# A change to a kernel

A Trainium2 kernel in Tile. Each change is traced through the code before it is run; then its result is given, and at the end why.

## The inputs

From the reference program:

~~~python
D_MODEL = 1024
BATCH = 1
SEQ = 256
DEPTH = 1
N_MIXERS = 3
GRID_W = 64
DEEPNORM_ALPHA = (2 * DEPTH) ** 0.25
DEEPNORM_BETA = (8 * DEPTH) ** -0.25
LN_EPS = 1e-5
GLA_HEADS = 4
GLA_KEY_DIM = D_MODEL // 2
GLA_VAL_DIM = D_MODEL
GLA_HEAD_K = GLA_KEY_DIM // GLA_HEADS
GLA_HEAD_V = GLA_VAL_DIM // GLA_HEADS
GLA_GATE_RANK = 16
GLA_TAU = 16.0
GLA_CHUNK = 64
GLA_NORM_EPS = 1e-6
GLA_IN_WIDTH = 2 * GLA_KEY_DIM + 2 * GLA_VAL_DIM + 2 * GLA_GATE_RANK
HYENA_ORDER = 2
HYENA_POS_EMB = 33
HYENA_FILTER_HIDDEN = 64
HYENA_DECAY_TARGET = 1e-2
HYENA_FAST_DECAY = 0.3
HYENA_SLOW_DECAY = 1.5
HYENA_WINDOW_SHIFT = 0.05
HYENA_FILTER_INIT = 0.05
NA_HEAD_DIM = 32
NA_HEADS = D_MODEL // NA_HEAD_DIM
NA_WIN_ROWS = 8
NA_WIN_COLS = 16
NA_QUERY_COLS = 16
NA_BAND_COLS = NA_WIN_COLS + NA_QUERY_COLS
N_EXPERTS = 32
TOP_K = 4
MOE_D_FF = D_MODEL
SWIGLU_ALPHA = 1.702
SWIGLU_LIMIT = 7.0
N_GLA_LAYERS = len(range(0, DEPTH, N_MIXERS))
N_NA_LAYERS = len(range(2, DEPTH, N_MIXERS))
~~~

The reference program's inputs, by name, type and shape:

~~~text
x: float32 [1, 256, 1024]
ln1_g: float32 [1, 1024]
ln1_b: float32 [1, 1024]
ln2_g: float32 [1, 1024]
ln2_b: float32 [1, 1024]
gla_w_in: float32 [1, 1024, 3104]
gla_gate_w2: float32 [1, 2, 16, 512]
gla_gate_b: float32 [1, 2, 512]
gla_norm_g: float32 [1, 256]
gla_w_out: float32 [1, 1024, 1024]
hy_w_in: float32 [0, 1024, 3072]
hy_b_in: float32 [0, 3072]
hy_conv_w: float32 [0, 3, 3072]
hy_conv_b: float32 [0, 3072]
hy_ffn_w1: float32 [0, 33, 64]
hy_ffn_b1: float32 [0, 64]
hy_sin_freq: float32 [0, 2, 64]
hy_ffn_w2: float32 [0, 64, 64]
hy_ffn_b2: float32 [0, 64]
hy_ffn_w3: float32 [0, 64, 4096]
hy_filt_bias: float32 [0, 2, 1024]
hy_w_out: float32 [0, 1024, 1024]
hy_b_out: float32 [0, 1024]
na_w_in: float32 [0, 1024, 3072]
na_b_in: float32 [0, 3072]
na_rpb: float32 [0, 32, 15, 31]
na_w_out: float32 [0, 1024, 1024]
na_b_out: float32 [0, 1024]
moe_router_w: float32 [1, 1024, 32]
moe_router_b: float32 [1, 32]
moe_w_gu: float32 [1, 32, 1024, 2048]
moe_b_gu: float32 [1, 32, 2048]
moe_w_down: float32 [1, 32, 1024, 1024]
moe_b_down: float32 [1, 32, 1024]
~~~

## The kernel

This version passes the check below.

~~~python
import concourse.bass as bass
import concourse.tile as tile
from concourse import mybir
from concourse._compat import with_exitstack
F32 = mybir.dt.float32
BF = mybir.dt.bfloat16
F32R = mybir.dt.float32r
I32 = mybir.dt.int32
U32 = mybir.dt.uint32
U8 = mybir.dt.uint8
AF = mybir.ActivationFunctionType
OP = mybir.AluOpType
AX = mybir.AxisListType
L, D, P = 256, 1024, 128
H, DK, DV = 4, 128, 256
NE, TOPK, CAP = 32, 4, 64
WIN = 3104
ALPHA = 2.0 ** 0.25
NSLOT = 23
NCH = 12
@with_exitstack
def encoder_kernel(ctx, tc, x, ln1_g, ln1_b, ln2_g, ln2_b, w_in, gate_w2, gate_b, norm_g, w_out,
                   router_w, router_b, w_gu, b_gu, w_down, b_down, out):
    nc = tc.nc
    dve, act, pe, pool, sync = nc.vector, nc.scalar, nc.tensor, nc.gpsimd, nc.sync
    ring = ctx.enter_context(tc.tile_pool(name="ring", bufs=1))
    fixed = ctx.enter_context(tc.tile_pool(name="fixed", bufs=1))
    work = ctx.enter_context(tc.tile_pool(name="work", bufs=2))
    psum = ctx.enter_context(tc.tile_pool(name="psum", bufs=1, space=bass.MemoryType.PSUM))
    dpool = ctx.enter_context(tc.tile_pool(name="dpool", bufs=1, space=bass.MemoryType.DRAM))
    ctx.enter_context(tc.manual_schedule())
    def slot(i, name, shape=(P, 2048), dt=F32):
        return ring.tile(list(shape), dt, name=name, tag=f"s{i}")
    def keep(shape, name, dt=F32, tag=None):
        return fixed.tile(list(shape), dt, name=name, **({"tag": tag} if tag else {}))
    def bank(i, name, shape=(P, 512), dt=F32):
        return psum.tile(list(shape), dt, name=name, tag=f"b{i}")
    def dram(t, off, ap):
        return bass.AP(tensor=t.tensor, offset=t.offset + off, ap=ap)
    def mm(o, l, r, start, stop):
        pe.matmul(o, l, r, start=start, stop=stop, skip_group_check=True)
    def mm3(o, lh, ll, rh, rl, start, stop):
        mm(o, lh, rh, start, False)
        mm(o, lh, rl, False, False)
        mm(o, ll, rh, False, stop)
    def cleave(src, hi, lo, eng):
        act.activation(hi, src, AF.Copy)
        eng.tensor_sub(lo, src, hi.bitcast(F32))
    def cleave_w(src, sh, sl, name, eng):
        hi, lo = (slot(i, name + p, (P, 2, 1024), F32R) for i, p in ((sh, "h"), (sl, "l")))
        cleave(src, hi, lo, eng)
        return hi, lo
    def copy(i, o, a):
        if i:
            act.activation(o, a, AF.Copy)
        else:
            dve.tensor_copy(o, a)
    order = [3, 18, 20, 6, 11, 7, 9, 4, 19, 13, 14, 21, 22, 2, 15, 5, 17, 12, 8, 16, 10, 1, 0]
    chunks = {}
    nload = [0]
    def weight(s, name, e, c, last=False):
        if last and c >= 8:
            t = slot(s, name, (P, 4, 512))
            h, j = divmod(c - 8, 2)
            n = 1 + (c == 11)
            for i in range(n):
                m = 4 // n
                sync.dma_start(t[:, i * m:(i + 1) * m, :],
                               dram(w_down, e * D * D + (j * 4 + i * m) * P * D + h * 512,
                                    [[D, P], [P * D, m], [1, 512]]))
            return t
        if c < 8:
            t = slot(s, name, (P, 2 * D))
            src = dram(w_gu, 0, [[2 * D, P], [1, 2 * D]])
            o = c * P * 2 * D
            big = D * 2 * D
        else:
            t = slot(s, name, (P, 2, D))
            src = dram(w_down, 0, [[D, P], [P * D, 2], [1, D]])
            o = (c - 8) * 2 * P * D
            big = D * D
        src = bass.AP(tensor=src.tensor, offset=src.offset + o + e * big, ap=[list(a) for a in src.ap])
        sync.dma_start(t, src)
        return t
    def next_slot():
        order.append(order.pop(0))
        return order[-1]
    late = {}
    def load_next():
        i = nload[0]
        if i == NCH * (NE - 5) and "ln2" not in late:
            if "rows" in late:
                late["ln2"] = slot(order.pop(0), "ln2", (P, 2, D))
                return
            late["rows"] = rows = slot(order.pop(0), "rows", (2, D))
            act.dma_start(rows[0:1], dram(ln2_g, 0, [[D, 1], [1, D]]))
            act.dma_start(rows[1:2], dram(ln2_b, 0, [[D, 1], [1, D]]))
        elif i < NCH * NE:
            chunks[i] = weight(next_slot(), f"w{i}", i // NCH, i % NCH, i // NCH == NE - 1)
            nload[0] += 1
    xs = slot(0, "xs", (P, 2, D))
    for t in range(2):
        for c in range(2):
            sync.dma_start(xs[:, t, c * 512:(c + 1) * 512], dram(x, t * P * D + c * 512, [[D, P], [1, 512]]))
    mis = slot(1, "mis")
    wgl = mis[:, 0:256].rearrange("p (k c) -> p k c", k=8)
    rw = mis[:, 256:512].rearrange("p (k c) -> p k c", k=8)
    ngb = mis[:, 768:1024]
    glow = mis[:33, 1024:1280]
    rbb = mis[:, 1536:1568]
    sum10 = mis[:, 1632:1696]
    lnT = keep((P, 16), "lnT")
    lnr = mis[:16, 1712:1840]
    sync.dma_start(wgl, dram(w_in, 3072, [[WIN, P], [P * WIN, 8], [1, 32]]))
    wgf = keep((P, 256), "wgf")
    wg = wgf.rearrange("p (k c) -> p k c", k=8)
    gT = wgf[:NE, :]
    c10 = keep((P, 2 * NE), "c10")
    sg = keep((P, 3, D), "sg", tag="xp")
    w2p = sg[:33, 2, :].rearrange("p (d c) -> p d c", d=2)
    pool.memset(w2p, 0.0)
    pool.memset(glow[32:33], 1.0)
    for d in range(2):
        act.dma_start(w2p[d * 16:(d + 1) * 16, d, :], dram(gate_w2, d * 16 * 512, [[512, 16], [1, 512]]))
    act.dma_start(w2p[32:33], dram(gate_b, 0, [[1024, 1], [512, 2], [1, 512]]))
    def load_in(ss, col, name):
        ts = []
        for c in range(4):
            t = slot(ss[c], f"{name}{c}", (P, 2, 1024))
            sync.dma_start(t, dram(w_in, 2 * c * P * WIN + col, [[WIN, P], [P * WIN, 2], [1, 1024]]))
            ts.append(t)
        return ts
    wqk = load_in((2, 3, 4, 5), 0, "wqk")
    sync.dma_start(ngb, dram(norm_g, 0, [[0, P], [1, DV]]))
    sync.dma_start(rw, dram(router_w, 0, [[NE, P], [P * NE, 8], [1, NE]]))
    sync.dma_start(rbb, dram(router_b, 0, [[0, P], [1, NE]]))
    sync.dma_start(lnr[0:8], dram(ln1_g, 0, [[P, 8], [1, P]]))
    sync.dma_start(lnr[8:16], dram(ln1_b, 0, [[P, 8], [1, P]]))
    wv = load_in((6, 7, 8, 9), 1024, "wv")
    ints = slot(19, "ints", (P, 10, P), I32)
    ji, jp, xor = (ints[:, i, :] for i in range(3))
    pool.iota(ji, pattern=[[1, P]], base=0, channel_multiplier=0)
    pool.iota(jp, pattern=[[0, P]], base=0, channel_multiplier=1)
    ident = keep((P, P), "ident")
    dve.tensor_tensor(ident, ji, jp, op=OP.is_equal)
    dve.tensor_tensor(xor, ji, jp, op=OP.bitwise_xor)
    alphai = work.tile([P, P], F32, name="alphai", tag="w")
    dve.tensor_scalar(alphai, ident, ALPHA, None, op0=OP.mult)
    tri = keep((P, P), "tri", BF)
    dve.tensor_tensor(tri, jp, ji, op=OP.is_lt)
    masks = keep((P, 7, P), "masks", U8, tag="wT")
    for i in range(7):
        mk = ints[:, 3 + i, :]
        dve.tensor_scalar(mk, xor, 1 << i, None, op0=OP.bitwise_and)
        pool.tensor_copy(masks[:, i, :], mk)
    ones = keep((P, P), "ones", BF)
    pool.memset(ones, 1.0)
    onesf = keep((P, P), "onesf")
    pool.memset(onesf, 1.0)
    iota32 = keep((P, NE), "iota32", U32)
    pool.iota(iota32, pattern=[[1, NE]], base=0, channel_multiplier=0)
    slots2 = keep((P, 2, CAP), "slots2")
    pool.iota(slots2, pattern=[[0, 2], [1, CAP]], base=1, channel_multiplier=0,
              allow_small_or_imprecise_dtypes=True)
    sel = keep((96, NE), "sel", BF)
    for r in range(3):
        dve.tensor_copy(sel[r * 32:(r + 1) * 32, :], ident[r * 32:(r + 1) * 32, r * 32:(r + 1) * 32])
    eps = keep((P, 2), "eps")
    pool.memset(eps[:, 0:1], 1e-6)
    pool.memset(eps[:, 1:2], 1e-5)
    dummy = keep((P, 1), "dummy")
    def preload(f):
        act.activation(dummy, eps[:, 0:1], f)
    wgs = slot(21, "wgs", (P, 2, 8, 32), F32R)
    wgs = (wgs[:, 0], wgs[:, 1])
    xT = (slot(10, "xTh", (P, 8, L), F32R), slot(22, "xTl", (P, 8, L), F32R))
    n = 0
    for t in range(2):
        for kk in range(2):
            pb = bank(n % 4, "pxT")
            for k in range(4):
                pe.transpose(pb[:, k * P:(k + 1) * P], xs[:, t, (kk * 4 + k) * P:(kk * 4 + k + 1) * P], ident)
            hi, lo = (v[:, kk * 4:kk * 4 + 4, t * P:(t + 1) * P] for v in xT)
            cleave(pb.rearrange("p (k t) -> p k t", k=4), hi, lo, dve)
            n += 1
            if n == 1:
                cleave(wgl, wgs[0], wgs[1], pool)
    pg = bank(4, "pglow")
    for k in range(8):
        mm3(pg[:32, :L], wgs[0][:, k, :], wgs[1][:, k, :], xT[0][:, k, :], xT[1][:, k, :], k == 0, k == 7)
    dve.tensor_copy(glow[:32], pg[:32, :L])
    wqk[0] = cleave_w(wqk[0], 16, 19, "wqk0", pool)
    A = slot(11, "A", (P, 2, H, L))
    na = slot(12, "na", (P, 4, 512))
    av = A.rearrange("p d (a h) t -> p (d a) (h t)", a=2)
    def gate_logits():
        for i in range(4):
            d, hh = divmod(i, 2)
            pb = bank(i, "plog")
            for h in range(2):
                hd = hh * 2 + h
                mm(pb[:, h * L:(h + 1) * L], w2p[:, d, hd * DK:(hd + 1) * DK], glow, True, True)
            dve.tensor_scalar(av[:, i, :], pb, 0.0, None, op0=OP.min)
            dve.scalar_tensor_tensor(na[:, i, :], av[:, i, :], 2.0, pb, op0=OP.mult, op1=OP.subtract)
        wqk[1] = cleave_w(wqk[1], 17, 2, "wqk1", dve)
        for i in range(4):
            act.activation(na[:, i, :], na[:, i, :], AF.Exp)
            if i == 1:
                wqk[2] = cleave_w(wqk[2], 18, 3, "wqk2", pool)
        wqk[3] = cleave_w(wqk[3], 20, 4, "wqk3", dve)
        for i in range(4):
            act.activation(na[:, i, :], na[:, i, :], AF.Ln, bias=1.0)
            dve.tensor_sub(av[:, i, :], av[:, i, :], na[:, i, :])
        for i in range(4):
            act.activation(av[:, i, :], av[:, i, :], AF.Exp, scale=1.0 / 16.0)
    QT = slot(13, "QT", (P, 2, H, L))
    KT = slot(14, "KT", (P, 2, H, L))
    KQ = slot(15, "KQ", (P, 2, H, L))
    scale = DK ** -0.5
    gate_logits()
    pqk = [bank(4 + h, "pqk") for h in range(H)]
    for c in range(4):
        hi, lo = wqk[c]
        for h in range(H):
            for j in range(2):
                cs = slice(j * 512 + h * DK, j * 512 + (h + 1) * DK)
                for kk in range(2):
                    k = 2 * c + kk
                    mm3(pqk[h][:, j * L:(j + 1) * L], hi[:, kk, cs], lo[:, kk, cs], xT[0][:, k, :], xT[1][:, k, :],
                        j == 0 and k == 0, k == 7)
        if c == 1:
            pt = bank(0, "plnT")
            pe.transpose(pt[:, :16], lnr, ident[:16, :16])
            dve.tensor_copy(lnT, pt[:, :16])
            dve.tensor_mul(wg, rw, lnT[:, 0:8][:, :, None].to_broadcast([P, 8, NE]))
            dve.tensor_reduce(sum10[:, :NE], wg.rearrange("p k e -> p e k"), axis=AX.X, op=OP.add)
            dve.tensor_mul(rw, rw, lnT[:, 8:16][:, :, None].to_broadcast([P, 8, NE]))
            dve.tensor_reduce(sum10[:, NE:], rw.rearrange("p k e -> p e k"), axis=AX.X, op=OP.add)
        if c == 2:
            pt = bank(1, "pc10")
            mm(pt[:, :64], onesf, sum10, True, True)
            dve.tensor_copy(c10, pt[:, :64])
            dve.tensor_add(c10[:, NE:], c10[:, NE:], rbb)
    steps = []
    def step(eng):
        i = len(steps)
        t = slot((16, 5, 17)[i % 3], f"step{i}", (P, 2, 1024), F32R)
        cleave((wv + wog)[i // 2][:, i % 2, :], t[:, 0], t[:, 1], eng)
        steps.append(t)
    wog = []
    step(dve)
    step(dve)
    for h in range(H):
        pb = pqk[h]
        act.activation(KQ[:, 1, h, :], pb[:, :L], AF.Copy, scale=scale)
        act.activation(KQ[:, 0, h, :], pb[:, L:], AF.Copy)
        dve.tensor_copy(KT[:, 0, h, :], pb[:, L:])
        pool.tensor_copy(KT[:, 1, h, :], KQ[:, 0, h, :])
        for j, d in ((0, 1), (1, 0)):
            dve.tensor_mul(QT[:, j, h, :], KQ[:, 1, h, :], A[:, d, h, :])
    step(dve)
    wog = load_in((19, 21, 2, 12), 2048, "wog")
    bg = slot(4, "bg", (96, 2 * D))
    bp = keep((96, 2 * D), "bp", BF)
    for r in range(3):
        sync.dma_start(bg[r * 32:(r + 1) * 32, :], dram(b_gu, 0, [[2 * D, NE], [1, 2 * D]]))
    for _ in range(4):
        load_next()
    bias_rows = [slice(64, 96), slice(32, 64), slice(64, 96)]
    def bias_sub(i):
        q = bias_rows[i]
        pool.tensor_sub(bg[q], bg[q], bp[q])
    def bias_copy(i):
        q = bias_rows[i]
        act.activation(bp[q], bg[q], AF.Copy)
    vob = (0, 1, 6, 7)
    pvo = {}
    def proj(i):
        k = i % 8
        hi, lo = steps[i][:, 0], steps[i][:, 1]
        for b in range(4):
            t, nn = divmod(b, 2)
            cs = slice(nn * 512, (nn + 1) * 512)
            ts = slice(t * P, (t + 1) * P)
            if k == 0:
                pvo[b] = bank(vob[b], "pvo")
            pb = pvo[b]
            mm3(pb, xT[0][:, k, ts], xT[1][:, k, ts], hi[:, cs], lo[:, cs], k == 0, k == 7)
            if i == 7:
                act.activation(vv[0][:, t, cs], pb, AF.Copy)
            elif i == 15:
                sgs = sg[:, t, cs]
                act.activation(sgs, pb, AF.Sigmoid)
                dve.tensor_mul(sgs, sgs, pb)
                pool.tensor_mul(sgs.rearrange("p (h v) -> p h v", h=2),
                                sgs.rearrange("p (h v) -> p h v", h=2),
                                ngb[:, None, :].to_broadcast([P, 2, DV]))
    AT = [keep((P, H, 2, P), f"AT{i}", tag=f"sw{i}") for i in range(2)]
    TT = [A, sg[:, 2, :].rearrange("p (d h m) -> p d h m", d=2, h=H)]
    tts = keep((P, D), "tts", tag="ya")
    off = 0
    for lev in range(2, 8):
        w = 2 * H * (L >> lev)
        TT.append(tts[:, off:off + w].rearrange("p (d h m) -> p d h m", d=2, h=H))
        off += w
    def qview(h, half, b):
        base = QT[:, 0, h, half * P:(half + 1) * P]
        ap = [list(base.ap[0]), [2 * b, P // (2 * b)], [H * L + b, 2]]
        if b > 1:
            ap.append([1, b])
        return bass.AP(tensor=base.tensor, offset=base.offset, ap=ap)
    scb = {}
    def score_level(lev):
        for hh in range(2):
            pb = bank(2 + (2 * (lev + 1) + hh) % 4, "psc")
            scb[lev, hh] = pb
            for h in range(2):
                hd = hh * 2 + h
                for half in range(2):
                    o = pb[:, (h * 2 + half) * P:(h * 2 + half + 1) * P]
                    kk = KQ[:, 0, hd, half * P:(half + 1) * P]
                    mm(o, kk, KQ[:, 1, hd, half * P:(half + 1) * P] if lev < 0 else qview(hd, half, 1 << lev),
                       True, True)
    def score_store(lev):
        for hh in range(2):
            dst = AT[0][:, hh * 2:hh * 2 + 2].rearrange("p h a t -> p (h a) t")
            src = scb[lev, hh].rearrange("p (a t) -> p a t", a=4)
            if lev < 0:
                dve.tensor_copy(dst, src)
            else:
                dve.copy_predicated(dst, masks[:, lev:lev + 1, :].to_broadcast([P, 4, P]), src)
    def advance(lev):
        b = 1 << lev
        tv = TT[lev].rearrange("p d h (m s) -> p d (h m) s", s=2)
        g = H * L // (2 * b)
        def decay(T, j, s, d):
            v = T[:, j].rearrange("p h (m s r) -> p (h m) s r", s=2, r=b)[:, :, s, :]
            dve.tensor_mul(v, v, tv[:, d, :, 1 - s:2 - s].to_broadcast([P, g, b]))
        for j in range(2):
            decay(KT, j, j, j)
        if lev < 6:
            for j in range(2):
                kv, kc = (T.rearrange("p h (m s r) -> p (h m) s r", s=2, r=2 * b)[:, :, j, :]
                          for T in (KT[:, j], KQ[:, 0]))
                act.activation(kc, kv, AF.Copy)
        decay(QT, 1, 1, 0)
        decay(QT, 0, 0, 1)
        t2 = TT[lev + 1].rearrange("p d h m -> p d (h m)")
        dve.tensor_mul(t2, tv[:, :, :, 0], tv[:, :, :, 1])
        score_store(lev)
    wo = []
    def load_wo(s):
        c = len(wo)
        t = slot(s, f"wo{c}", (P, 4, 512))
        sync.dma_start(t, dram(w_out, (c % 2) * 4 * P * D + (c // 2) * 512, [[D, P], [P * D, 4], [1, 512]]))
        wo.append(t)
    wos = []
    def step_wo(s, eng):
        i = len(wos)
        t = slot(s, f"wos{i}", (P, 2, 2, 512), F32R)
        cleave(wo[i // 2][:, i % 2 * 2:i % 2 * 2 + 2, :], t[:, 0], t[:, 1], eng)
        wos.append(t)
    vv = []
    score_level(-1)
    score_store(-1)
    for lev in range(7):
        score_level(lev)
        advance(lev)
        if lev == 0:
            load_next()
        proj(2 * lev)
        step(dve)
        if lev == 1:
            bias_copy(0)
            bias_sub(2)
        proj(2 * lev + 1)
        if lev < 6:
            step(dve)
        if lev == 0:
            act.activation(bp, bg, AF.Copy)
            bias_sub(0)
            bias_sub(1)
        elif lev < 3:
            bias_copy(lev)
        if lev == 1:
            vv.append(slot(8, "vv", (P, 2, D)))
        elif lev == 4:
            load_wo(21)
        elif lev == 5:
            load_wo(2)
        elif lev < 6:
            load_next()
            if lev == 2:
                load_next()
    step_wo(5, pool)
    load_wo(15)
    for jt in range(2):
        pb = bank(2 + jt, "poff")
        for h in range(H):
            js, is_ = slice(jt * P, (jt + 1) * P), slice((1 - jt) * P, (2 - jt) * P)
            mm(pb[:, h * P:(h + 1) * P], KT[:, jt, h, js], QT[:, 1 - jt, h, is_], True, True)
        copy(jt, AT[1][:, :, jt, :], pb.rearrange("p (h t) -> p h t", h=H))
    load_next()
    load_next()
    preload(AF.Sigmoid)
    proj(14)
    load_wo(12)
    step_wo(17, pool)
    proj(15)
    preload(AF.Sqrt)
    ss = work.tile([P, 2, H], F32, name="ss", bufs=1)
    rstd = work.tile([P, 2, H], F32, name="rstd", bufs=1)
    o2 = sg
    junk = keep((P, DV), "junk", tag="ya")
    o2T = [slot(i, f"o2T{i}", (P, 2, 4, L), F32R) for i in (8, 1)]
    po = {}
    def values(t, hh):
        pb = bank(4 - t * 2 + hh, "po")
        hs = slice(hh * 2, hh * 2 + 2)
        for h in range(2):
            hd = hh * 2 + h
            for jt in range(2):
                lhs = AT[0][:, hd, t, :] if jt == t else AT[1][:, hd, jt, :]
                mm(pb[:, h * DV:(h + 1) * DV], lhs, vv[0][:, jt, hd * DV:(hd + 1) * DV], jt == 0, jt == 1)
        for h in range(2):
            hd = hh * 2 + h
            act.activation(junk, pb[:, h * DV:(h + 1) * DV], AF.Square, accum_out=ss[:, t, hd:hd + 1])
        act.activation(rstd[:, t, hs], ss[:, t, hs], AF.Sqrt, scale=1.0 / DV, bias=eps[:, 0:1])
        dve.reciprocal(rstd[:, t, hs], rstd[:, t, hs])
        for h in range(2):
            hd = hh * 2 + h
            cs = slice(hd * DV, (hd + 1) * DV)
            dve.scalar_tensor_tensor(o2[:, t, cs], pb[:, h * DV:(h + 1) * DV], rstd[:, t, hd:hd + 1], sg[:, t, cs],
                                     op0=OP.mult, op1=OP.mult)
    def turn_o(t, kk):
        pb = bank(6 + kk, "poT")
        for k in range(4):
            kb = kk * 4 + k
            pe.transpose(pb[:, k * P:(k + 1) * P], o2[:, t, kb * P:(kb + 1) * P], ident)
        hi, lo = (o2T[kk][:, i, :, t * P:(t + 1) * P] for i in range(2))
        cleave(pb.rearrange("p (k t) -> p k t", k=4), hi, lo, dve)
    values(0, 0)
    step_wo(16, dve)
    values(0, 1)
    values(1, 0)
    turn_o(0, 0)
    turn_o(0, 1)
    step_wo(10, dve)
    values(1, 1)
    zT = keep((P, 8, P), "zT", tag="sw0")
    ln1 = (keep((P, D), "ln1g", tag="sw1"), keep((P, D), "ln1b", tag="ya"))
    act.dma_start(ln1[0], dram(ln1_g, 0, [[0, P], [1, D]]))
    act.dma_start(ln1[1], dram(ln1_b, 0, [[0, P], [1, D]]))
    ph = {}
    def out_proj(t, nn, k0=0, k1=8):
        if k0 == 0:
            ph[t, nn] = bank(((0, 1), (2, 3))[t][nn], "ph")
        for k in range(k0, k1):
            w = wos[nn * 4 + k // 2][:, :, k % 2, :]
            o = o2T[k // 4][:, :, k % 4, t * P:(t + 1) * P]
            mm3(ph[t, nn], o[:, 0], o[:, 1], w[:, 0], w[:, 1], k == 0, k == 7)
    xp = keep((P, 2, 3, D), "xp", BF, tag="xp")
    lnst = work.tile([P, 2, 2, 6], F32, name="lnst", bufs=1)
    mv = work.tile([P, 2, 2], F32, name="mv", bufs=1)
    rs = work.tile([P, 2], F32, name="rs", bufs=1)
    sd = work.tile([P, 2], F32, name="sd", bufs=1)
    posp = keep((P, 2, NE), "posp")
    gate = keep((P, 2, NE), "gate")
    mask = keep((P, 2, NE), "mask", BF)
    eqs = keep((P, 2, TOPK, NE), "eqs", tag="wT")
    dfs = work.tile([P, 2, TOPK], F32, name="dfs", bufs=1)
    exs = work.tile([P, 2, TOPK], F32, name="exs", bufs=1)
    sm = work.tile([P, 2], F32, name="sm", bufs=1)
    lg = work.tile([P, 2, NE], F32, name="lg", bufs=1)
    pl = []
    def residual(t, nn, n=1):
        w = 512 // n
        for i in range(n):
            cs = slice(nn * 512 + i * w, nn * 512 + (i + 1) * w)
            dve.scalar_tensor_tensor(xs[:, t, cs], xs[:, t, cs], ALPHA, ph[t, nn][:, i * w:(i + 1) * w],
                                     op0=OP.mult, op1=OP.add)
        dve.bn_stats(lnst[:, t, nn, :], xs[:, t, nn * 512:(nn + 1) * 512])
    def turn_z(t, nn, n=1):
        pb = bank(6 + nn, "pzT")
        for i in range(n):
            ks = range(i * 4 // n, (i + 1) * 4 // n)
            for k in ks:
                kb = nn * 4 + k
                pe.transpose(pb[:, k * P:(k + 1) * P], xs[:, t, kb * P:(kb + 1) * P], ident)
            act.activation(zT[:, nn * 4 + ks[0]:nn * 4 + ks[-1] + 1, :],
                           pb[:, ks[0] * P:(ks[-1] + 1) * P].rearrange("p (k t) -> p k t", k=len(ks)), AF.Copy)
    def stats(t):
        dve.bn_aggr(mv[:, t, :], lnst[:, t])
        act.activation(sd[:, t:t + 1], mv[:, t, 1:2], AF.Sqrt, bias=eps[:, 1:2])
        dve.tensor_scalar(lg[:, t, :], c10[:, :NE], mv[:, t, 0:1], None, op0=OP.mult)
    def inverse(t):
        dve.reciprocal(rs[:, t:t + 1], sd[:, t:t + 1])
        dve.scalar_tensor_tensor(lg[:, t, :], c10[:, NE:], sd[:, t:t + 1], lg[:, t, :], op0=OP.mult, op1=OP.subtract)
    def router(t, k0, k1):
        if not pl:
            pl.append(bank(0, "plg"))
        if t and len(pl) == 1:
            pl.append(bank(2, "plg"))
        for k in range(k0, k1):
            mm(pl[t][:, :NE], zT[:, k, :], wg[:, k, :], k == 0, k == 7)
    def normed(t, nn, nb=None):
        cs = slice(nn * 512, (nn + 1) * 512)
        if nb is None:
            dve.tensor_scalar(xs[:, t, cs], xs[:, t, cs], mv[:, t, 0:1], rs[:, t:t + 1], op0=OP.subtract, op1=OP.mult)
        else:
            act.activation(xs[:, t, cs], xs[:, t, cs], AF.Identity, scale=rs[:, t:t + 1], bias=nb)
    def first_part(t, nn):
        cs = slice(nn * 512, (nn + 1) * 512)
        act.activation(xp[:, t, 0, cs], xs[:, t, cs], AF.Copy)
    rests = [keep((P, D), "rest", tag="bdn"), zT.rearrange("p k t -> p (k t)")]
    def part(t, nn, i, eng=pool):
        cs = slice(nn * 512, (nn + 1) * 512)
        rest = rests[t][:, cs]
        if i == 0:
            eng.tensor_sub(rest, xs[:, t, cs], xp[:, t, 0, cs])
        elif i == 1:
            act.activation(xp[:, t, 1, cs], rest, AF.Copy)
        else:
            eng.tensor_sub(xp[:, t, 2, cs], rest, xp[:, t, 1, cs])
    mx = work.tile([P, 2, 8], F32, name="mx", bufs=1)
    mi = work.tile([P, 2, 8], U32, name="mi", bufs=1)
    oh0 = work.tile([P, 2, CAP], BF, name="oh")
    pp = []
    def top(t):
        dve.tensor_add(lg[:, t, :], lg[:, t, :], pl[t][:, :NE])
        dve.max(mx[:, t, :], lg[:, t, :])
        dve.max_index(mi[:, t, :], mx[:, t, :], lg[:, t, :])
        dve.tensor_tensor(eqs[:, t], iota32[:, None, :].to_broadcast([P, TOPK, NE]),
                          mi[:, t, :TOPK, None].to_broadcast([P, TOPK, NE]), op=OP.is_equal)
        with nc.allow_low_precision(reason="0 or 1"):
            dve.tensor_reduce(mask[:, t, :], eqs[:, t].rearrange("p k e -> p e k"), axis=AX.X, op=OP.add)
        if t == 0:
            pp.append(bank(1, "ppos"))
            mm(pp[0][:, :NE], tri, mask[:, 0, :], True, True)
            mm(pp[0][:, NE:2 * NE], ones, mask[:, 0, :], False, False)
        else:
            mm(pp[0][:, NE:2 * NE], tri, mask[:, 1, :], False, True)
    def places():
        dve.scalar_tensor_tensor(posp.rearrange("p t e -> p (t e)"), pp[0][:, :2 * NE], 1.0,
                                 mask.rearrange("p t e -> p (t e)"), op0=OP.add, op1=OP.mult)
        dve.tensor_tensor(oh0, slots2, posp[:, :, 0:1].to_broadcast([P, 2, CAP]), op=OP.is_equal)
    px0 = []
    def gather0(i):
        if not px0:
            px0.extend(bank(6 + kk, "pxg") for kk in range(2))
        for kk in range(2):
            for t in range(2):
                for k in range(4):
                    mm(px0[kk][:, k * CAP:(k + 1) * CAP], xp[:, t, i, (kk * 4 + k) * P:(kk * 4 + k + 1) * P],
                       oh0[:, t, :], t == 0 and i == 0 and k == 0, t == 1 and i == 2)
    def gates():
        dve.tensor_sub(dfs, mx[:, :, :TOPK], mx[:, :, 0:1].to_broadcast([P, 2, TOPK]))
        for t in range(2):
            act.activation(exs[:, t], dfs[:, t], AF.Exp, scale=rs[:, t:t + 1], accum_out=sm[:, t:t + 1])
        dve.reciprocal(sm, sm)
        dve.tensor_mul(exs, exs, sm[:, :, None].to_broadcast([P, 2, TOPK]))
        for t in range(2):
            dve.tensor_mul(eqs[:, t], eqs[:, t], exs[:, t, :, None].to_broadcast([P, TOPK, NE]))
        dve.tensor_reduce(gate, eqs.rearrange("p t k e -> p t e k"), axis=AX.X, op=OP.add)
    def bias_mm(pgl, e):
        for c in range(4):
            mm(pgl[c // 2][(c % 2) * 64:(c % 2) * 64 + 64, :], sel[:, e:e + 1].to_broadcast([96, CAP]),
               bp[:, c * 512:(c + 1) * 512], True, False)
    acc = {}
    def start_acc(t, nn):
        acc[t * 2 + nn] = bank(t * 2 + nn, "acc")
        mm(acc[t * 2 + nn], alphai, rests[0][:, nn * 512:(nn + 1) * 512], True, False)
    def affine(t, nn):
        cs = slice(nn * 512, (nn + 1) * 512)
        r = rests[0][:, cs]
        dve.tensor_add(r, xp[:, t, 0, cs], xp[:, t, 1, cs])
        dve.tensor_add(r, r, xp[:, t, 2, cs])
        dve.tensor_mul(r, r, ln1[0][:, cs])
        dve.tensor_add(r, r, ln1[1][:, cs])
    out_proj(0, 0, 0, 4)
    turn_o(1, 0)
    turn_o(1, 1)
    out_proj(0, 0, 4, 6)
    out_proj(1, 0, 0, 2)
    step_wo(5, pool)
    out_proj(1, 0, 2, 4)
    step_wo(17, dve)
    out_proj(1, 0, 4, 6)
    step_wo(16, dve)
    out_proj(0, 0, 6, 8)
    residual(0, 0)
    out_proj(1, 0, 6, 8)
    residual(1, 0)
    step_wo(10, pool)
    out_proj(0, 1, 0, 2)
    turn_z(0, 0)
    out_proj(1, 1, 0, 2)
    router(0, 0, 4)
    out_proj(0, 1, 2, 4)
    turn_z(1, 0)
    out_proj(1, 1, 2, 4)
    router(1, 0, 4)
    out_proj(0, 1, 4, 8)
    residual(0, 1)
    stats(0)
    out_proj(1, 1, 4, 6)
    turn_z(0, 1)
    inverse(0)
    normed(0, 0)
    first_part(0, 0)
    part(0, 0, 0)
    normed(0, 1)
    first_part(0, 1)
    part(0, 1, 0)
    out_proj(1, 1, 6, 8)
    residual(1, 1, 2)
    router(0, 4, 8)
    turn_z(1, 1, 2)
    stats(1)
    pgu0 = [bank(4 + i, f"pgu{i}") for i in range(2)]
    bias_mm(pgu0, 0)
    router(1, 4, 8)
    part(0, 0, 1)
    part(0, 0, 2)
    part(0, 1, 1)
    top(0)
    inverse(1)
    nb1 = work.tile([P, 1], F32, name="nb1", bufs=1)
    dve.scalar_tensor_tensor(nb1, mv[:, 1, 0:1], -1.0, rs[:, 1:2], op0=OP.mult, op1=OP.mult)
    normed(1, 0)
    normed(1, 1, nb1)
    first_part(1, 0)
    first_part(1, 1)
    part(1, 0, 0)
    top(1)
    places()
    part(1, 1, 0, dve)
    part(0, 1, 2)
    part(1, 0, 1)
    part(1, 1, 1)
    part(1, 0, 2, dve)
    part(1, 1, 2, dve)
    for i in range(3):
        gather0(i)
    sx = keep((P, 2, 512), "sx", tag="sw0")
    xgf = sx[:, 0, :]
    xg = xgf.rearrange("p (k s) -> p k s", k=8)
    tmp = {}
    def open_tiles():
        tmp["g"] = keep((P, 2, 512), "gl", tag="sw1")
        tmp["ya"] = keep((P, 2, 512), "ya", tag="ya")
        tmp["bdn"] = keep((NE, D), "bdn", tag="bdn")
        act.dma_start(tmp["bdn"], dram(b_down, 0, [[D, NE], [1, D]]))
    wT = keep((P, L), "wT", tag="wT")
    turn = [0]
    def misc(name):
        turn[0] ^= 1
        return bank(6 + turn[0], name)
    def scaled(pbs, xg):
        for h in range(2):
            o, i = xg[:, h * 4:h * 4 + 4, :], pbs[h].rearrange("p (k s) -> p k s", k=4)
            g, b = (lnT[:, j * 8 + h * 4:j * 8 + h * 4 + 4][:, :, None].to_broadcast([P, 4, CAP]) for j in range(2))
            dve.tensor_mul(o, i, g)
            dve.tensor_add(o, o, b)
    def gather(pcol, xg):
        oh = work.tile([P, 2, CAP], BF, name="oh")
        for t in range(2):
            dve.tensor_scalar(oh[:, t, :], slots2[:, 0, :], pcol(t), None, op0=OP.is_equal)
        pb = misc("pxg")
        for k in range(8):
            for i in range(6):
                mm(pb[:, k * CAP:(k + 1) * CAP], xp[:, i // 3, i % 3, k * P:(k + 1) * P], oh[:, i // 3, :],
                   i == 0, i == 5)
        return lambda: scaled((pb[:, :4 * CAP], pb[:, 4 * CAP:]), xg)
    def combine_w(pcol, gcol):
        pb = misc("pW")
        for t in range(2):
            w = work.tile([P, 2, CAP], F32, name="w", tag="w")
            dve.tensor_scalar(w, slots2, pcol(t), gcol(t), op0=OP.is_equal, op1=OP.mult)
            pe.transpose(pb[:, t * P:(t + 1) * P], w.rearrange("p a s -> p (a s)"), ident)
        return lambda: act.activation(wT, pb[:, :L], AF.Copy)
    def first_product(chunk, xg, pgl, bias, after=None, between=None):
        if not pgl:
            pgl = [bank(4 + i, f"pgu{i}") for i in range(2)]
            bias(pgl)
        for k in range(8):
            w = chunk(k)
            for c in range(4):
                mm(pgl[c // 2][(c % 2) * 64:(c % 2) * 64 + 64, :], xg[:, k, :], w[:, c * 512:(c + 1) * 512],
                   False, k == 7)
            if after:
                after()
            if between:
                between(k)
        return pgl
    def swiglu(pgl, fill, post=()):
        g, l, s, aT = tmp["g"][:, 0, :], tmp["g"][:, 1, :], sx[:, 1, :], tmp["ya"][:, 1, :]
        dve.tensor_scalar(g, pgl[0], 7.0, None, op0=OP.min)
        act.activation(s, g, AF.Sigmoid, scale=1.702)
        dve.tensor_scalar(l, pgl[1], 7.0, -7.0, op0=OP.min, op1=OP.max)
        dve.scalar_tensor_tensor(l, l, 1.0, g, op0=OP.add, op1=OP.mult)
        for f in fill:
            f()
        pb = misc("paT")
        for c in range(4):
            if c % 2 == 0:
                cs = slice(c * P, (c + 2) * P)
                dve.tensor_mul(s[:, cs], l[:, cs], s[:, cs])
            pe.transpose(pb[:, c * P:(c + 1) * P], s[:, c * P:(c + 1) * P], ident)
        act.activation(aT, pb, AF.Copy)
        for f in post:
            f()
    def second_product(chunk, after=None):
        y, aT = tmp["ya"][:, 0, :], tmp["ya"][:, 1, :]
        py = misc("py")
        for c in range(4):
            w = chunk(8 + c)
            for j in range(2):
                kk = 2 * c + j
                a0 = (kk % 4) * P + (kk // 4) * CAP
                for h in range(2):
                    mm(py[h * 64:(h + 1) * 64, :], aT[:, a0:a0 + CAP], w[:, j, h * 512:(h + 1) * 512],
                       kk == 0, kk == 7)
            if after:
                after()
        act.activation(y, py, AF.Copy)
    def last_expert(pgl, chunk, after):
        g, l, s, aT = tmp["g"][:, 0, :], tmp["g"][:, 1, :], sx[:, 1, :], tmp["ya"][:, 1, :]
        ys = (tmp["ya"][:, 0, :], xgf)
        pb = misc("paT")
        py = {}
        def turn(i):
            h = slice(i * 256, (i + 1) * 256)
            dve.tensor_scalar(g[:, h], pgl[0][:, h], 7.0, None, op0=OP.min)
            act.activation(s[:, h], g[:, h], AF.Sigmoid, scale=1.702)
            dve.tensor_scalar(l[:, h], pgl[1][:, h], 7.0, -7.0, op0=OP.min, op1=OP.max)
            dve.scalar_tensor_tensor(l[:, h], l[:, h], 1.0, g[:, h], op0=OP.add, op1=OP.mult)
            dve.tensor_mul(s[:, h], l[:, h], s[:, h])
            for c in (2 * i, 2 * i + 1):
                pe.transpose(pb[:, c * P:(c + 1) * P], s[:, c * P:(c + 1) * P], ident)
            act.activation(aT[:, h], pb[:, h], AF.Copy)
        def quarter(h, c, i):
            w = chunk(8 + 2 * h + c)
            for j in (2 * i, 2 * i + 1):
                a0 = j * P + c * CAP
                mm(py[h][(j % 2) * 64:(j % 2) * 64 + 64, :], aT[:, a0:a0 + CAP], w[:, j, :],
                   c == 0 and i == 0, c == 1 and i == 1)
        def spill(h):
            for t in range(2):
                mm(acc[t * 2 + h], wT[:, t * P:(t + 1) * P], ys[h], False, True)
            after(h)
        turn(0)
        py[0] = misc("py")
        quarter(0, 0, 0)
        turn(1)
        preload(AF.Sqrt)
        quarter(0, 1, 0)
        quarter(0, 0, 1)
        quarter(0, 1, 1)
        act.activation(ys[0], py[0], AF.Copy)
        py[1] = misc("py")
        quarter(1, 0, 0)
        quarter(1, 0, 1)
        spill(0)
        quarter(1, 1, 0)
        quarter(1, 1, 1)
        act.activation(ys[1], py[1], AF.Copy)
        spill(1)
    def scatter(last=False):
        y = tmp["ya"][:, 0, :]
        for t in range(2):
            for h in range(2):
                mm(acc[t * 2 + h], wT[h * 64:(h + 1) * 64, t * P:(t + 1) * P], y[h * 64:(h + 1) * 64, :], False, last)
    def pcol(e):
        return lambda t: posp[:, t, e:e + 1]
    def gcol(e):
        return lambda t: gate[:, t, e:e + 1]
    while nload[0] < NSLOT:
        load_next()
    scaled([pb[:, :4 * CAP] for pb in px0], xg)
    cnt = keep((1, 8), "cnt", I32)
    def overflow():
        hold = order[:4]
        many = nc.values_load(cnt[0:1, 0:1], min_val=0, max_val=L)
        with tc.If(many > CAP):
            cols = dpool.tile([2, 2, P, NE], F32, name="cols")
            for j, src in ((0, posp), (1, gate)):
                for t in range(2):
                    sync.dma_start(cols[j, t], src[:, t, :])
            with tc.For_i(0, NE, 1) as e:
                pg = work.tile([P, 2, 2], F32, name="pg", bufs=1)
                row = slot(hold[2], "row", (1, 2 * D))
                with nc.allow_non_contiguous_dma(reason="a column"):
                    for j in range(2):
                        for t in range(2):
                            base = cols[j, t]
                            sync.dma_start(pg[:, j, t:t + 1],
                                           bass.AP(tensor=base.tensor, offset=base.offset + e, ap=[[NE, P], [1, 1]]))
                sync.dma_start(row, bass.AP(tensor=b_gu.tensor, offset=b_gu.offset + e * (2 * D),
                                            ap=[[2 * D, 1], [1, 2 * D]]))
                for r in range(1, L // CAP):
                    dve.tensor_scalar(pg[:, 0, :], pg[:, 0, :], float(CAP), None, op0=OP.subtract)
                    p_, g_ = (lambda t: pg[:, 0, t:t + 1]), (lambda t: pg[:, 1, t:t + 1])
                    xo = slot(hold[3], "xo", (P, 8, CAP))
                    gather(p_, xo)()
                    combine_w(p_, g_)()
                    def chunk(c):
                        return weight(hold[c % 2], f"o{r}_{c}", e, c)
                    def bias_row(pgl):
                        for c in range(4):
                            mm(pgl[c // 2][(c % 2) * 64:(c % 2) * 64 + 64, :], onesf[0:1, :CAP],
                               row[:, c * 512:(c + 1) * 512], True, False)
                    pgl = first_product(chunk, xo, None, bias_row)
                    swiglu(pgl, [])
                    second_product(chunk)
                    scatter()
    e_over = NE - 2
    pending = False
    for e in range(NE):
        fill, post = [], []
        end = e == NE - 1
        def early(k):
            if k == 4:
                combine_w(pcol(e), gcol(e))()
        def first(k):
            if 2 <= k < 6:
                start_acc(*divmod(k - 2, 2))
            if k < 4:
                affine(*divmod(k, 2))
            elif k == 4:
                gates()
                preload(AF.Sigmoid)
        pgl = first_product(lambda c: chunks[NCH * e + c], xg, None if e else pgu0, lambda pgl: bias_mm(pgl, e), load_next,
                            early if end else first if e == 0 else None)
        if end:
            break
        if pending:
            scatter()
        if e == 0:
            open_tiles()
        if e == 1:
            for t in range(2):
                pt = misc("pgT")
                pe.transpose(pt[:NE, :P], gate[:, t, :], ident)
                act.activation(gT[:, t * P:(t + 1) * P], pt[:NE, :P], AF.Copy)
            pc = misc("pcnt")
            for t in range(2):
                mm(pc[:1, :NE], ones[:, :1], mask[:, t, :], t == 0, t == 1)
            cmax = keep((1, 8), "cmax")
            dve.max(cmax, pc[:1, :NE])
            dve.tensor_copy(cnt, cmax)
        if e == 2:
            for t in range(2):
                for nn in range(2):
                    mm(acc[t * 2 + nn], gT[:, t * P:(t + 1) * P], tmp["bdn"][:, nn * 512:(nn + 1) * 512], False, False)
        fill.append(combine_w(pcol(e), gcol(e)))
        post.append(gather(pcol(e + 1), xg))
        swiglu(pgl, fill, post)
        second_product(lambda c: chunks[NCH * e + c], load_next)
        if e == e_over:
            scatter()
            overflow()
        pending = e != e_over
        if e == NE - 3:
            rows, ln2 = late["rows"], late["ln2"]
            for j in range(2):
                for c in range(2):
                    pb = misc("pln2")
                    mm(pb, ident[0:2, j:j + 1].to_broadcast([2, P]), rows[:, c * 512:(c + 1) * 512], True, True)
                    act.activation(ln2[:, j, c * 512:(c + 1) * 512], pb, AF.Copy)
    st2 = work.tile([P, 2, 2, 6], F32, name="st2", bufs=1)
    mv2 = work.tile([P, 2, 2], F32, name="mv2", bufs=1)
    rs2 = work.tile([P, 2], F32, name="rs2", bufs=1)
    nb2 = work.tile([P, 1], F32, name="nb2", bufs=1)
    z = slot(next_slot(), "z", (P, 2, D))
    halves = [slice(0, 512), slice(512, 1024)]
    def stats2(h):
        for t in range(2):
            dve.bn_stats(st2[:, t, h, :], acc[t * 2 + h])
            if h:
                dve.bn_aggr(mv2[:, t, :], st2[:, t])
                act.activation(rs2[:, t:t + 1], mv2[:, t, 1:2], AF.Sqrt, bias=eps[:, 1:2])
    def store(t, a, b):
        sync.dma_start(dram(out, t * P * D + a, [[D, P], [1, b - a]]), z[:, t, a:b])
    def spread(t, h):
        dve.scalar_tensor_tensor(z[:, t, halves[h]], acc[t * 2 + h], mv2[:, t, 0:1], ln2[:, 0, halves[h]],
                                 op0=OP.subtract, op1=OP.mult)
    def shift(t, h):
        dve.scalar_tensor_tensor(z[:, t, halves[h]], z[:, t, halves[h]], rs2[:, t:t + 1], ln2[:, 1, halves[h]],
                                 op0=OP.mult, op1=OP.add)
    last_expert(pgl, lambda c: chunks[NCH * (NE - 1) + c], stats2)
    dve.reciprocal(rs2, rs2)
    dve.scalar_tensor_tensor(nb2, mv2[:, 1, 0:1], -1.0, rs2[:, 1:2], op0=OP.mult, op1=OP.mult)
    zh = z[:, 1, halves[1]]
    act.activation(zh, acc[3], AF.Identity, scale=rs2[:, 1:2], bias=nb2)
    pool.tensor_mul(zh, zh, ln2[:, 0, halves[1]])
    pool.tensor_add(zh, zh, ln2[:, 1, halves[1]])
    for t, h in ((0, 0), (0, 1), (1, 0)):
        spread(t, h)
        shift(t, h)
        store(t, h * 512, h * 512 + 512)
    store(1, 512, D)
_INS = ['x', 'ln1_g', 'ln1_b', 'ln2_g', 'ln2_b', 'gla_w_in', 'gla_gate_w2', 'gla_gate_b', 'gla_norm_g',
        'gla_w_out', 'moe_router_w', 'moe_router_b', 'moe_w_gu', 'moe_b_gu', 'moe_w_down', 'moe_b_down']
_OUT = (1, L, D)
def kernel(**inputs):
    import numpy as _np
    import concourse.bacc as _bacc
    from concourse.bass_utils import run_bass_kernel_spmd as _run
    nc = _bacc.Bacc("TRN2", target_bir_lowering=False, num_devices=1, dynamic_dma_scratch_size=64)
    arrays, args = {}, []
    for name in _INS:
        a = _np.ascontiguousarray(inputs[name])
        arrays[f"in_{name}_dram"] = a
        args.append(nc.dram_tensor(f"in_{name}_dram", a.shape, mybir.dt.from_np(a.dtype), kind="ExternalInput").ap())
    args.append(nc.dram_tensor("out_0_dram", _OUT, F32, kind="ExternalOutput").ap())
    with tile.TileContext(nc) as tc:
        encoder_kernel(tc, *args)
    r = _run(nc, [arrays], core_ids=[0])
    return r.results[0]["out_0_dram"]
~~~

## The check

Each version is built for the chip and then run in the instruction-level simulator with its race detector on. The run must end, and the outputs must be finite and agree with the reference within bounds. A version can fail by a data race, a semaphore race, a deadlock, NaN or inf, wrong values, a read of memory that it has not written, or a refusal by the build. The simulator fills memory that was never written with NaN and refuses most reads of bytes that still belong to an earlier tile. Tile gives a tile its slot at its first write; tiles of one tag take their slots in the order in which the code first writes them, while other ready work may be reordered; a deadlock over slots is found when the kernel is built.

## Change 1, to the kernel above

~~~diff
--- before.py
+++ after.py
@@ -651,7 +651,7 @@
         tmp["ya"] = keep((P, 2, 512), "ya", tag="ya")
         tmp["bdn"] = keep((NE, D), "bdn", tag="bdn")
         act.dma_start(tmp["bdn"], dram(b_down, 0, [[D, NE], [1, D]]))
-    wT = keep((P, L), "wT", tag="wT")
+    wTs = [keep((P, L), "wT", tag="wT"), wgf]
     turn = [0]
     def misc(name):
         turn[0] ^= 1
@@ -672,7 +672,7 @@
                 mm(pb[:, k * CAP:(k + 1) * CAP], xp[:, i // 3, i % 3, k * P:(k + 1) * P], oh[:, i // 3, :],
                    i == 0, i == 5)
         return lambda: scaled((pb[:, :4 * CAP], pb[:, 4 * CAP:]), xg)
-    def combine_w(pcol, gcol):
+    def combine_w(pcol, gcol, wT):
         pb = misc("pW")
         for t in range(2):
             w = work.tile([P, 2, CAP], F32, name="w", tag="w")
@@ -693,14 +693,12 @@
             if between:
                 between(k)
         return pgl
-    def swiglu(pgl, fill, post=()):
-        g, l, s, aT = tmp["g"][:, 0, :], tmp["g"][:, 1, :], sx[:, 1, :], tmp["ya"][:, 1, :]
+    def swiglu(pgl, aT, post=()):
+        g, l, s = tmp["g"][:, 0, :], tmp["g"][:, 1, :], sx[:, 1, :]
         dve.tensor_scalar(g, pgl[0], 7.0, None, op0=OP.min)
         act.activation(s, g, AF.Sigmoid, scale=1.702)
         dve.tensor_scalar(l, pgl[1], 7.0, -7.0, op0=OP.min, op1=OP.max)
         dve.scalar_tensor_tensor(l, l, 1.0, g, op0=OP.add, op1=OP.mult)
-        for f in fill:
-            f()
         pb = misc("paT")
         for c in range(4):
             if c % 2 == 0:
@@ -710,8 +708,7 @@
         act.activation(aT, pb, AF.Copy)
         for f in post:
             f()
-    def second_product(chunk, after=None):
-        y, aT = tmp["ya"][:, 0, :], tmp["ya"][:, 1, :]
+    def second_product(chunk, y, aT, after=None):
         py = misc("py")
         for c in range(4):
             w = chunk(8 + c)
@@ -747,7 +744,7 @@
                    c == 0 and i == 0, c == 1 and i == 1)
         def spill(h):
             for t in range(2):
-                mm(acc[t * 2 + h], wT[:, t * P:(t + 1) * P], ys[h], False, True)
+                mm(acc[t * 2 + h], wTs[(NE - 1) % 2][:, t * P:(t + 1) * P], ys[h], False, True)
             after(h)
         turn(0)
         py[0] = misc("py")
@@ -766,11 +763,10 @@
         quarter(1, 1, 1)
         act.activation(ys[1], py[1], AF.Copy)
         spill(1)
-    def scatter(last=False):
-        y = tmp["ya"][:, 0, :]
-        for t in range(2):
+    def scatter(wT, y, ts=(0, 1)):
+        for t in ts:
             for h in range(2):
-                mm(acc[t * 2 + h], wT[h * 64:(h + 1) * 64, t * P:(t + 1) * P], y[h * 64:(h + 1) * 64, :], False, last)
+                mm(acc[t * 2 + h], wT[h * 64:(h + 1) * 64, t * P:(t + 1) * P], y[h * 64:(h + 1) * 64, :], False, False)
     def pcol(e):
         return lambda t: posp[:, t, e:e + 1]
     def gcol(e):
@@ -801,9 +797,11 @@
                 for r in range(1, L // CAP):
                     dve.tensor_scalar(pg[:, 0, :], pg[:, 0, :], float(CAP), None, op0=OP.subtract)
                     p_, g_ = (lambda t: pg[:, 0, t:t + 1]), (lambda t: pg[:, 1, t:t + 1])
-                    xo = slot(hold[3], "xo", (P, 8, CAP))
+                    own = slot(hold[3], "own")
+                    xo = own[:, 0:512].rearrange("p (k s) -> p k s", k=8)
+                    yo, ao, wo_ = own[:, 512:1024], own[:, 1024:1536], own[:, 1536:1792]
                     gather(p_, xo)()
-                    combine_w(p_, g_)()
+                    combine_w(p_, g_, wo_)()
                     def chunk(c):
                         return weight(hold[c % 2], f"o{r}_{c}", e, c)
                     def bias_row(pgl):
@@ -811,17 +809,18 @@
                             mm(pgl[c // 2][(c % 2) * 64:(c % 2) * 64 + 64, :], onesf[0:1, :CAP],
                                row[:, c * 512:(c + 1) * 512], True, False)
                     pgl = first_product(chunk, xo, None, bias_row)
-                    swiglu(pgl, [])
-                    second_product(chunk)
-                    scatter()
+                    swiglu(pgl, ao)
+                    second_product(chunk, yo, ao)
+                    scatter(wo_, yo)
     e_over = NE - 2
-    pending = False
     for e in range(NE):
-        fill, post = [], []
+        post = []
         end = e == NE - 1
         def early(k):
+            if k == 3:
+                scatter(wTs[(e - 1) % 2], tmp["ya"][:, 0, :])
             if k == 4:
-                combine_w(pcol(e), gcol(e))()
+                combine_w(pcol(e), gcol(e), wTs[e % 2])()
         def first(k):
             if 2 <= k < 6:
                 start_acc(*divmod(k - 2, 2))
@@ -834,15 +833,49 @@
                             early if end else first if e == 0 else None)
         if end:
             break
-        if pending:
-            scatter()
         if e == 0:
             open_tiles()
+        if e == 0:
+            pt = misc("pgT")
+            for t in range(2):
+                pe.transpose(pt[:NE, t * P:(t + 1) * P], gate[:, t, :], ident)
+            act.activation(gT, pt[:NE, :L], AF.Copy)
         if e == 1:
             for t in range(2):
-                pt = misc("pgT")
-                pe.transpose(pt[:NE, :P], gate[:, t, :], ident)
-                act.activation(gT[:, t * P:(t + 1) * P], pt[:NE, :P], AF.Copy)
+                for nn in range(2):
+                    mm(acc[t * 2 + nn], gT[:, t * P:(t + 1) * P], tmp["bdn"][:, nn * 512:(nn + 1) * 512], False, False)
+        if e == 2:
+            pc = misc("pcnt")
+            for t in range(2):
+                mm(pc[:1, :NE], ones[:, :1], mask[:, t, :], t == 0, t == 1)
+            cmax = keep((1, 8), "cmax")
+            dve.max(cmax, pc[:1, :NE])
+            dve.tensor_copy(cnt, cmax)
+        combine_w(pcol(e), gcol(e), wTs[e % 2])()
+        def first(k):
+            if 2 <= k < 6:
+                start_acc(*divmod(k - 2, 2))
+            if k < 4:
+                affine(*divmod(k, 2))
+            elif k == 4:
+                gates()
+                preload(AF.Sigmoid)
+        pgl = first_product(lambda c: chunks[NCH * e + c], xg, None if e else pgu0, lambda pgl: bias_mm(pgl, e), load_next,
+                            early if end else first if e == 0 else None)
+        if end:
+            break
+        if e == 0:
+            open_tiles()
+        if e == 0:
+            pt = misc("pgT")
+            for t in range(2):
+                pe.transpose(pt[:NE, t * P:(t + 1) * P], gate[:, t, :], ident)
+            act.activation(gT, pt[:NE, :L], AF.Copy)
+        if e == 1:
+            for t in range(2):
+                for nn in range(2):
+                    mm(acc[t * 2 + nn], gT[:, t * P:(t + 1) * P], tmp["bdn"][:, nn * 512:(nn + 1) * 512], False, False)
+        if e == 2:
             pc = misc("pcnt")
             for t in range(2):
                 mm(pc[:1, :NE], ones[:, :1], mask[:, t, :], t == 0, t == 1)
@@ -853,14 +886,16 @@
             for t in range(2):
                 for nn in range(2):
                     mm(acc[t * 2 + nn], gT[:, t * P:(t + 1) * P], tmp["bdn"][:, nn * 512:(nn + 1) * 512], False, False)
-        fill.append(combine_w(pcol(e), gcol(e)))
-        post.append(gather(pcol(e + 1), xg))
-        swiglu(pgl, fill, post)
-        second_product(lambda c: chunks[NCH * e + c], load_next)
+        combine_w(pcol(e), gcol(e), wTs[e % 2])()
+        take_x = gather(pcol(e + 1), xg)
+        if e:
+            scatter(wTs[(e - 1) % 2], tmp["ya"][:, 0, :], (0,))
+            post.append(lambda: scatter(wTs[(e - 1) % 2], tmp["ya"][:, 0, :], (1,)))
+        post.append(take_x)
+        swiglu(pgl, tmp["ya"][:, 1, :], post)
+        second_product(lambda c: chunks[NCH * e + c], tmp["ya"][:, 0, :], tmp["ya"][:, 1, :], load_next)
         if e == e_over:
-            scatter()
             overflow()
-        pending = e != e_over
         if e == NE - 3:
             rows, ln2 = late["rows"], late["ln2"]
             for j in range(2):
~~~

### Trace

**Step 1. Hunks in order.**
- `wTs = [keep(... tag="wT"), wgf]`: two weight buffers. The second is the fixed tile `wgf`, which also holds `wg` and `gT`.
- `combine_w`, `swiglu`, `second_product` and `scatter` take their buffers as arguments, and `scatter` also gains `ts`.
- `spill` reads `wTs[1]`, since (32-1)%2 = 1.
- The overflow body keeps `xo`, `yo`, `ao` and `wo_` inside one ring tile `own`, columns 0 to 1792 of 2048.
- `early` gains a scatter at k == 3.
- The main loop: after `first_product`, `if end: break` and `open_tiles()`, the hunk adds the gT transposes (e == 0), the bias product (e == 1), the count (e == 2), a `combine_w`, a second `def first`, a second `first_product`, a second break and a second `open_tiles()`, followed by those same blocks again.
- The tail: another `combine_w`, the gather, a split scatter, `swiglu` and `second_product`.

**Step 2. The loop body assembled, e = 0.** In order: `first_product(... pgu0 ... load_next, first)`; `open_tiles()`; `pt = misc("pgT")` and the copy into gT; `combine_w(pcol(0), gcol(0), wTs[0])`; `first_product` again with `pgu0` and `first`; `open_tiles()` again; gT again; `combine_w` again; gather; `swiglu`; `second_product`. Does anything guard the second pass? `if end: break` fires only at e = 31. The body therefore runs two first products for each expert from 0 to 30. At e = 31 the first break is taken.

**Step 3. What the doubled product computes.** `first_product` issues `mm(..., False, k == 7)`. At e = 0 `pgl` is `pgu0` both times, so the second pass adds the product onto the same banks b4 and b5. With `first_mm` absent and the bits set, the Trainium skill's PSUM page says that a matmul adds. Hence expert 0 gets bias + 2·product, which is finite and wrong. For e ≥ 1 the second call makes new tiles in b4 and b5 and starts them with `bias_mm`, so those experts are recomputed correctly. The e = 0 result alone would be a value fault, if the kernel gets that far.

**Step 4. `first` run twice at e = 0.** `affine` rebuilds `r` from `xp`, so it is repeatable. `start_acc` opens new acc tiles in b0..b3 with start=True, which is also repeatable. `gates()` is not: `dve.tensor_mul(eqs[:, t], eqs[:, t], exs...)` multiplies eqs a second time, so gate would hold squared weights. This also adds accesses to `eqs` later in the program, so the tile's lifetime moves.

**Step 5. Lifetime of `eqs` against `wT`.** `eqs = keep((P, 2, TOPK, NE), "eqs", tag="wT")` and `wTs[0] = keep((P, L), "wT", tag="wT")` share one slot, because `fixed` has bufs=1. A tile gets its slot at its first write, and an earlier tile gives it up only after all of its accessors. The first write of `wT` is `act.activation(wT, pb[:, :L], AF.Copy)`. Does `combine_w` issue it straight away? It returns a lambda, and the added line ends in `()`, so it is issued between the two first products.

The accessors of `eqs` are `top`, the first `gates()`, and now the second `gates()` at k == 4 of the second pass. The copy into `wT` must therefore wait for the second `gates()`.

**Step 6. Does the second `gates()` wait for that copy?** Its `dve.tensor_mul(eqs...)` reads `exs`, written by `act.activation(exs[:, t], dfs[:, t], AF.Exp, ...)`. Those Exps stand after the `wT` copy in the ACT stream. The whole kernel is inside `tc.manual_schedule()`, which suggests that each engine keeps the written order. ACT's queue is strict FIFO by the skill.

The ring is then: ACT's `wT` copy waits for the release of `eqs`; the release waits for DVE's second multiply; the multiply waits for ACT's second Exp; the Exp stands behind the copy. In the kernel before the change `gates()` ran once, ahead of any `combine_w`, so the release could come first.

**Step 7. Could reordering dissolve it?** The second Exp has no data dependence on `wT`, so a scheduler free to move it ahead of the copy could escape. The printed lines do not show what `manual_schedule` allows. Its name, and the hand-placed order throughout, point against such a move.

**Step 8. Ring slots for the weight chunks.** The preload stops at nload = 23. The first pass at e = 0 calls `load_next` after each k and so writes chunk 23 into the slot of chunk 0. The second pass reads `chunks[0]` again, so DMA 23 must wait for that later matmul. On separate queues this resolves: sync waits while PE goes on with chunks 0 to 7, all loaded. If slots were given in whole-program order it would be a second ring.

Until nload reaches 324, each expert now advances nload by 8 + 8 + 4 = 20 and consumes 12. At e = 0 nload goes 23 → 43, and at e = 1 → 63. The loads run ahead: chunk 63 is issued during e = 1 and wants the slot of chunk 40, which belongs to expert 3.

At nload = 324, reached at about e = 15, `late["rows"]` is written by `act.dma_start(rows[0:1], ...)`. Its slot belongs to a chunk near 301, expert 25. ACT would then stand waiting for PE to finish with that chunk, which itself needs ACT's `aT` copies from experts 15 onward. That is a second slot deadlock under the written order.

**Step 9. `bdn` against `rest`.** The first `open_tiles()` issues `act.dma_start(tmp["bdn"], ...)` into tag bdn, held by `rests[0]`, which the second `affine` and `start_acc` still use. These run on DVE and PE at k < 6. The affine steps precede the second `gates()` on DVE, and PE needs only them, so this wait resolves without ACT. No ring here.

**Step 10. `wgf` as the second weight buffer.** At e = 1 the first bias product reads gT, then `combine_w(..., wTs[1])` overwrites all of `wgf`, and the second bias product at e = 1 and the one at e = 2 read gT again. They would take scatter weights instead of gates: ordered and finite, but wrong. The b_down term is also added three times.

**Step 11. Overflow block.** `own` is (P, 2048); the slices end at 1792 and are disjoint. `wo_` is 256 wide, matching `pb[:, :L]`. Nothing is out of bounds.

**Step 12. Weighing.** The forecast is a slot deadlock found at build time: the `wT` copy on ACT against the second `gates()` at e = 0, with the ACT load of `rows` as another ring. If reordering dissolved both, wrong values would follow from steps 3, 4 and 10. A pass is scarcely conceivable.

Verdict before the run: it deadlocks (chance of passing: 2 in 100).

### Result

The version deadlocked.

~~~text
DeadlockException: Deadlock detected!
Tile wT_1351 (needed by I-1477, InstActivation from kernel.py::681) is waiting for a slot of tag 'wT' (without tag= or offset=, a tile's tag is its name) of pool 'fixed' (bufs=1); all of that tag's slots are held by eqs_1059.
Tile w31_1482 (needed by I-1483, InstDMACopy from kernel.py::83) is waiting for a slot of tag 's19' of pool 'ring' (bufs=1); all of that tag's slots are held by w8_761.
If the tiles on a line above must be live at the same time, raise bufs= for their tag or give some of them another tag.
  line 952, in kernel: with tile.TileContext(nc) as tc:
~~~

## Trying a fix

Steps 5 and 6 found it: `wT_1351`, needed by I-1477, is the copy in `combine_w`; `eqs_1059` awaits the second `gates()`. The line for `w31_1482` follows: `w8_761` awaits expert 0's `second_product` behind that ring. The repeated block must go, once-only work kept.

~~~diff
--- before.py
+++ after.py
@@ -853,39 +853,4 @@
             dve.tensor_copy(cnt, cmax)
         combine_w(pcol(e), gcol(e), wTs[e % 2])()
-        def first(k):
-            if 2 <= k < 6:
-                start_acc(*divmod(k - 2, 2))
-            if k < 4:
-                affine(*divmod(k, 2))
-            elif k == 4:
-                gates()
-                preload(AF.Sigmoid)
-        pgl = first_product(lambda c: chunks[NCH * e + c], xg, None if e else pgu0, lambda pgl: bias_mm(pgl, e), load_next,
-                            early if end else first if e == 0 else None)
-        if end:
-            break
-        if e == 0:
-            open_tiles()
-        if e == 0:
-            pt = misc("pgT")
-            for t in range(2):
-                pe.transpose(pt[:NE, t * P:(t + 1) * P], gate[:, t, :], ident)
-            act.activation(gT, pt[:NE, :L], AF.Copy)
-        if e == 1:
-            for t in range(2):
-                for nn in range(2):
-                    mm(acc[t * 2 + nn], gT[:, t * P:(t + 1) * P], tmp["bdn"][:, nn * 512:(nn + 1) * 512], False, False)
-        if e == 2:
-            pc = misc("pcnt")
-            for t in range(2):
-                mm(pc[:1, :NE], ones[:, :1], mask[:, t, :], t == 0, t == 1)
-            cmax = keep((1, 8), "cmax")
-            dve.max(cmax, pc[:1, :NE])
-            dve.tensor_copy(cnt, cmax)
-        if e == 2:
-            for t in range(2):
-                for nn in range(2):
-                    mm(acc[t * 2 + nn], gT[:, t * P:(t + 1) * P], tmp["bdn"][:, nn * 512:(nn + 1) * 512], False, False)
-        combine_w(pcol(e), gcol(e), wTs[e % 2])()
         take_x = gather(pcol(e + 1), xg)
         if e:
~~~

With one `gates()`, every use of `eqs` precedes the first write of `wT`, and each expert again loads and uses 12 chunks. The bias product reads `gT` at e = 1 before `combine_w` overwrites `wgf`; the later one goes with the block. The delayed scatter keeps weights by parity and ends before `y` is rewritten. What remains open is a hidden fault in the overflow body's `own` tile or in the bank turns; by the code both close, so a pass is likely. Chance of passing: 90 in 100.

The patched version passed the check.

The pass confirms that removing the repeated block breaks the ring. It does not show whether the overflow branch ran, and the patched version was not run on a chip. The patch cures the fault and gives up only the repetition: both weight buffers and the delayed scatter stay.

"each expert again loads and uses 12 chunks" is false for loads: e = 25 loads 10, e = 30 loads 3 and e = 31 none. The patch removes two later bias products, the repeat at e = 1 and the one at e = 2.

## Why change 1 failed

A tile that shares a single-slot tag gets its slot only after every accessor of the earlier tile, by the check's slot rule and step 5. An engine that stands at such a first write must therefore not be one that those accessors still need.

Before the change `gates()` ran once, with its Exps on ACT ahead of every `combine_w`, and that protected the copy. The patched version restores that order.

On a chip. The build stops while the instructions are being ordered, so no program exists and nothing reaches a chip.

The trace in hindsight. The verdict was right, and by the real cause: steps 5 and 6 close the ring that the message names. Step 6's release also needs the `tensor_reduce` over `eqs`, which changes nothing.

Step 8 is false in "chunk 63 is issued during e = 1": that trip would issue 43 to 62, and 63 would be the first load of e = 2. Its later figures recount correctly: nload would be 323 entering e = 15, so `rows` would fall there.

Step 7 left open what `manual_schedule` allows; the result settles that the second Exp was not moved ahead.

The faults of steps 3, 4 and 10 and the `rows` ring were never reached. The patched version has none of them: one `first_product` and one `gates()`, one b_down product before `wgf` is overwritten, and 12 calls of `load_next` per expert up to expert 30.

To carry over. When a change repeats or moves code, look for a tile whose last access now comes after the first write of a later tile that must take its slot, and check whether that access needs, directly or through other engines, work that stands behind that write on the waiting engine.
